# A change to a kernel

A Trainium2 kernel in raw Bass. Each change is traced through the code before it is run; then its result is given, and at the end why.

## The inputs

From the reference program:

~~~python
D_MODEL = 1024
BATCH = 1
SEQ = 512
DEPTH = 2
CHUNK = 64
EPS = 1e-6
D_RNN = 1536
RNN_BLOCKS = 16
BLOCK_W = D_RNN // RNN_BLOCKS
CONV_WIDTH = 4
LRU_C = 8.0
HEAD_DIM = 64
N_Q_HEADS = D_MODEL // HEAD_DIM
N_KV_HEADS = 2
GROUP = N_Q_HEADS // N_KV_HEADS
WINDOW = 128
WINDOW_CHUNKS = WINDOW // CHUNK
KEYS_PER_BLOCK = WINDOW_CHUNKS * CHUNK
NEG_INF = -1e30
D_FF = ((8 * D_MODEL // 3 + 255) // 256) * 256
kernel_name = "yoco_rglru_swa_sink_alibi_sandwich"
_drawn_inputs = setup_inputs
def setup_inputs(seed: int = 0) -> dict:
    key = jax.random.key(seed)
    ks = jax.random.split(key, 24)
    n_a = DEPTH // 2
    n_b = DEPTH - n_a
    f32 = jnp.float32
    nrm = lambda k, shape, fan: jax.random.normal(k, shape, f32) * fan ** -0.5
    gain = lambda k, shape: 1.0 + 0.05 * jax.random.normal(k, shape, f32)
    a0 = jax.random.uniform(ks[9], (n_a, D_RNN), f32, 0.9, 0.999)
    sig = a0 ** (1.0 / LRU_C)
    return {
        "x": jax.random.normal(ks[0], (BATCH, SEQ, D_MODEL), f32),
        "a_w_in": nrm(ks[1], (n_a, D_MODEL, 2 * D_RNN), D_MODEL),
        "a_conv_w": nrm(ks[2], (n_a, CONV_WIDTH, D_RNN), CONV_WIDTH),
        "a_conv_b": 0.01 * jax.random.normal(ks[3], (n_a, D_RNN), f32),
        "a_w_rg": nrm(ks[4], (n_a, RNN_BLOCKS, BLOCK_W, BLOCK_W), BLOCK_W),
        "a_b_rg": 0.01 * jax.random.normal(ks[5], (n_a, RNN_BLOCKS, BLOCK_W), f32),
        "a_w_ig": nrm(ks[6], (n_a, RNN_BLOCKS, BLOCK_W, BLOCK_W), BLOCK_W),
        "a_b_ig": 0.01 * jax.random.normal(ks[7], (n_a, RNN_BLOCKS, BLOCK_W), f32),
        "a_lam": jnp.log(sig / (1.0 - sig)),
        "a_w_out": nrm(ks[8], (n_a, D_RNN, D_MODEL), D_RNN),
        "kv_norm": gain(ks[10], (D_MODEL,)),
        "w_kv": nrm(ks[11], (D_MODEL, 2 * N_KV_HEADS * HEAD_DIM), D_MODEL),
        "b_w_q": nrm(ks[12], (n_b, D_MODEL, N_Q_HEADS * HEAD_DIM), D_MODEL),
        "b_sinks": jax.random.normal(ks[13], (n_b, N_Q_HEADS), f32),
        "b_w_o": nrm(ks[14], (n_b, N_Q_HEADS * HEAD_DIM, D_MODEL), N_Q_HEADS * HEAD_DIM),
        "ffn_w_gu": nrm(ks[15], (DEPTH, D_MODEL, 2 * D_FF), D_MODEL),
        "ffn_w_down": nrm(ks[16], (DEPTH, D_FF, D_MODEL), D_FF),
        "mix_pre": gain(ks[17], (DEPTH, D_MODEL)),
        "mix_post": gain(ks[18], (DEPTH, D_MODEL)),
        "ffn_pre": gain(ks[19], (DEPTH, D_MODEL)),
        "ffn_post": gain(ks[20], (DEPTH, D_MODEL)),
    }
def setup_inputs(seed=0):
    import zlib
    import numpy as np
    out = dict(_drawn_inputs(seed))
    spreads = {}
    factors = {'a_b_rg': 23.658, 'a_b_ig': 8.0}
    for name, (base, spread) in spreads.items():
        noise = np.random.default_rng([zlib.crc32(name.encode()), seed]).standard_normal(out[name].shape)
        drawn = base * np.exp(spread * noise) if base else spread * noise
        out[name] = __import__('jax').numpy.asarray(drawn.astype(out[name].dtype))
    for name, factor in factors.items():
        out[name] = (out[name] * factor).astype(out[name].dtype)
    return out
~~~

## The kernel

This version passes the check below. Parts that the changes do not touch are left out, as marked.

~~~python
import concourse.bass as bass
from concourse import mybir
from contextlib import ExitStack
F32 = mybir.dt.float32
F32R = mybir.dt.float32r
BF16 = mybir.dt.bfloat16
I32 = mybir.dt.int32
ALU = mybir.AluOpType
ACT = mybir.ActivationFunctionType
AX = mybir.AxisListType
P = 128
D, S, R, FF = 1024, 512, 1536, 2816
DC, RC, FC = D // P, R // P, FF // P
TC = S // P
BW = 96
HD, HEADS, CHUNK = 64, 16, 64
EPS = 1e-6
MASKED = 1e33
W_COLS = 1024
# ... lines 20 to 23 left out
T_KV = T_DN[0] + FC
T_K, T_V = T_KV, T_KV + 2
T_Q = T_KV + 2
Q_TILE = [T_KV + 1, T_KV + 3] + [T_Q + m for m in range(2, DC)]
T_O = T_Q + DC
# ... lines 29 to 31 left out
LAST_K = 4
RI_AT = [0, 256, 640 - 128]
# ... lines 34 to 36 left out
R_CONV_W, R_CONV_B, R_BRG, R_BIG, R_LAM, R_KV, R_Q, R_ROWS = 0, 48, 60, 72, 84, 96, 104, 112
START_PARTS = [(0, 0, 4), (0, 4, 8), (1, 0, 4), (1, 4, 8), (2, 0, 8), (3, 0, 8)]
PAIRS_H = HEADS // 2
# ... lines 40 to 50 left out
def raw_count(t):
    n = 0
    while t >= 0:
        n += 16 * dmas_of(t)
        t = raw_before(t)
    return n
# ... lines 57 to 65 left out
def trunk(nc, x, a_w_in, a_conv_w, a_conv_b, a_w_rg, a_b_rg, a_w_ig, a_b_ig, a_lam, a_w_out,
# ... lines 67 to 81 left out
    raw = sb("raw", [P, 4, W_COLS])
    w_hi = sb("w_hi", [P, 4, W_COLS], F32R)
    w_lo = sb("w_lo", [P, 4, W_COLS], F32R)
# ... lines 85 to 96 left out
    rnn = sb("rnn", [P, R_ROWS])
# ... lines 98 to 107 left out
    y_hi = sb("y_hi", [P, RC, S], F32R)
    y_lo = sb("y_lo", [P, RC, S], F32R)
# ... lines 110 to 113 left out
    t_i = sb("t_i", [P, 3, S])
# ... lines 115 to 117 left out
    gate = sb("gate", [P, 4, S], F32, at["work"])
# ... lines 119 to 135 left out
    v_diag = sb("v_diag", [P, 2 * TC, 2, CHUNK])
    v_hi = sb("v_hi", [P, 2 * TC, P], F32R)
# ... lines 138 to 157 left out
    with ExitStack() as ctx:
        ps = ctx.enter_context(nc.psum_tensor("ps", [P, 8, S], F32))
# ... lines 160 to 165 left out
        def turned_v(half):
            return bank(half).rearrange("p (c n) -> p c n", n=P)
        def sem(name):
            return ctx.enter_context(nc.semaphore(name))
# ... lines 170 to 174 left out
        raw_landed = [sem(f"raw_landed{s}") for s in range(4)]
# ... lines 176 to 187 left out
        raw_scaled = sem("raw_scaled")
        w_hi_ready = sem("w_hi_ready")
        w_lo_ready = sem("w_lo_ready")
        tiles_done = sem("tiles_done")
# ... lines 192 to 216 left out
        gelu_ready = sem("gelu_ready")
        state_ready = sem("state_ready")
        y_ready = sem("y_ready")
        yhi_ready = sem("yhi_ready")
        ylo_ready = sem("ylo_ready")
# ... lines 222 to 229 left out
        vdiag_ready = sem("vdiag_ready")
        khi_ready = sem("khi_ready")
        v_turned = sem("v_turned")
        vhi_ready = sem("vhi_ready")
# ... lines 234 to 256 left out
        def _(sp):
            def raw_free(t):
                if raw_before(t) >= 0:
                    sp.wait_ge(w_lo_ready, raw_before(t) + 1)
            def chunks(t, src):
                raw_free(t)
                dst = raw[:, t % 4, :].rearrange("p (k n) -> p k n", n=P)
                sp.dma_start(dst, src).then_inc(raw_landed[t % 4], 16)
            def rows(t, src):
                raw_free(t)
                sp.dma_start(raw[:, t % 4, :], src).then_inc(raw_landed[t % 4], 16)
# ... lines 268 to 271 left out
            def load_gates(t):
# ... lines 273 to 275 left out
                else:
                    sp.wait_ge(w_lo_ready, t - 8 + 1)
                for b, r0, n, k, p0 in ri_parts:
                    lo = RI_AT[k] + BW * b
                    sp.dma_start(ri_raw[p0:p0 + n, which, lo:lo + BW], rg_v[which][r0:r0 + n, b, g, :])\
                        .then_inc(ri_landed[which], 16)
            def load_gains(b):
                if b == 0:
                    sp.wait_ge(w_lo_ready, T_OUT)
                else:
                    sp.wait_ge(h_ready, TC * b)
                sp.dma_start(gpost[:, :], gain_post[b].broadcast_to([P, D])).then_inc(post_landed, 16)
                if b == 0 or b == 2:
                    if b == 2:
                        sp.wait_ge(hn_ready, TC)
                    sp.dma_start(gpre[:, :], gain_pre[b].broadcast_to([P, D])).then_inc(pre_landed, 16)
# ... lines 292 to 307 left out
            sp.dma_start(sinks_in[:, :], b_sinks[0:1, :].broadcast_to([P, HEADS])).then_inc(params_landed, 16)
# ... lines 309 to 317 left out
            def load_ffn(f):
# ... lines 319 to 322 left out
                for k in range(FC):
                    rows(T_DN[f] + k, dn_v[f][k])
            load_ffn(0)
            def load_queries(m):
                t = Q_TILE[m]
                raw_free(t)
                for g in range(2):
                    dst = raw[:, t % 4, :].rearrange("p (k n) -> p k n", n=P)[:, :, HD * g:HD * g + HD]
                    sp.dma_start(dst, q_v[:, :, g, m, :]).then_inc(raw_landed[t % 4], 16)
            chunks(T_K, kv_v[:, :, 0, :])
            load_queries(0)
            chunks(T_V, kv_v[:, :, 1, :])
            for m in range(1, DC):
                load_queries(m)
            for m in range(DC):
                t = T_O + m
                raw_free(t)
                for g in range(2):
                    sp.dma_start(raw[HD * g:HD * g + HD, t % 4, :], o_v[g, m, :, :]).then_inc(raw_landed[t % 4], 16)
# ... lines 342 to 347 left out
            for half in range(2):
                sp.wait_ge(h_ready, 4 * TC + half)
                cols = slice(half * S, half * S + S)
                sp.dma_start(out[0, S - P:S, cols], h[:, TC - 1, cols]).then_inc(out_stored, 16)
            sp.wait_ge(out_stored, 16 * (TC + 1))
        @block.gpsimd
        def _(pool):
# ... lines 355 to 361 left out
                                    pattern=[[-1, P]], channel_multiplier=1).then_inc(ident_ready, 1)
            nc.gpsimd.memset(ri_raw[:, :, :], 0.0).then_inc(zero_ready, 1)
            for n in range(HEADS):
                nc.gpsimd.memset(slopes[:, n:n + 1], -(2.0 ** (-8.0 * (n + 1) / HEADS)))
            nc.gpsimd.iota(dist_i[:, :], pattern=[[-1, WIN]], base=CHUNK, channel_multiplier=1)\
                .then_inc(consts_ready, 1)
# ... lines 368 to 407 stand in the diff
                if t >= T_END:
                    return
                if is_gate_tile(t):
                    which = t % 8 - R_TILE
                    act.wait_ge(ri_landed[which], 96 * (t // 8 + 1))
                elif T_KV <= t < T_O:
                    act.wait_ge(raw_scaled, scaled_index(t) + 1)
                else:
                    act.wait_ge(raw_landed[t % 4], raw_count(t))
                if t >= 4:
                    act.wait_ge(tiles_done, t - 3)
                if is_gate_tile(t):
                    nc.scalar.copy(w_hi[:, t % 4, 0:RI_COLS], ri_raw[:, t % 8 - R_TILE, :]).then_inc(w_hi_ready, 1)
                else:
                    nc.scalar.copy(w_hi[:, t % 4, :], raw[:, t % 4, :]).then_inc(w_hi_ready, 1)
# ... lines 423 to 427 left out
            def x_high(b, t):
                act.wait_ge(turned, TC * b + t + 1)
                nc.scalar.copy(x_hi[:, :, t * P:(t + 1) * P], turned_in(t)).then_inc(xhi_ready, 1)
# ... lines 431 to 437 left out
            def first_high(i):
                t, k0, k1 = START_PARTS[i]
                act.wait_ge(first_turned, i + 1)
                nc.scalar.copy(x_hi[:, k0:k1, t * P:(t + 1) * P], turned_in(t)[:, k0:k1, :]).then_inc(first_hi, 1)
            square_x(0)
            square_x(1)
            split_hi(0)
# ... lines 445 to 447 left out
            split_hi(1)
            square_x(3)
            first_high(4)
            split_hi(2)
# ... lines 452 to 454 left out
            def tanh_i(g):
                for j in range(3):
                    c = 3 * g + j
                    act.wait_ge(tiles_done, 8 * g + I_TILE + 1)
                    if g > 0:
                        act.wait_ge(ylo_ready, c - 2)
                    nc.scalar.activation(t_i[:, j, :], bank((12 * g + 9 + j) % 8), ACT.Tanh,
                                         bias=half_b[:, RC + c:RC + c + 1], scale=0.5).then_inc(ti_ready, 1)
            def tanh_r(g):
                for j in range(3):
# ... lines 465 to 467 left out
                    act.wait_ge(tiles_done, 8 * g + R_TILE + 1)
                    if g > 0:
                        act.wait_ge(state_ready, c - 2)
# ... lines 471 to 483 left out
            def xc_high(g, j):
                act.wait_ge(conv_ready, 3 * g + j + 1)
                nc.scalar.copy(xc_hi[:, j, :], xc[:, j, :]).then_inc(xchi_ready, 1)
            def gelu(g, j):
                c = 3 * g + j
                act.wait_ge(tiles_done, 8 * g + 3 + j + 1)
                if c >= 4:
                    act.wait_ge(y_ready, c - 3)
                nc.scalar.activation(gate[:, c % 4, :], bank((12 * g + 3 + j) % 8), ACT.Gelu_apprx_tanh)\
                    .then_inc(gelu_ready, 1)
            def y_high(g, j):
                c = 3 * g + j
                act.wait_ge(y_ready, c + 1)
                nc.scalar.copy(y_hi[:, c, :], t_i[:, j, :]).then_inc(yhi_ready, 1)
# ... lines 498 to 538 left out
            def boundary(b):
                n = last_tile[b]
                split_hi(n)
# ... lines 542 to 547 left out
                split_hi(n + 1)
                x_high(b, 1)
                split_hi(n + 2)
                pre(b, 2)
                split_hi(n + 3)
# ... lines 553 to 555 left out
                split_hi(n + 4)
                x_high(b, 3)
            boundary(0)
            def ffn(f):
                def silu(n):
                    act.wait_ge(tiles_done, T_GU[f] + 2 * n + 1)
                    nc.scalar.activation(hid_f[:, n, 1, :], bank(2 * n % 8), ACT.Silu).then_inc(silu_ready, 1)
                def hid_high(n):
                    act.wait_ge(hid_ready, FC * f + n + 1)
                    nc.scalar.copy(hid[:, n, 0, :], hid_f[:, n, 1, :]).then_inc(hidhi_ready, 1)
                for p in range(1, 2 * FC):
                    split_hi(T_GU[f] + p + 3)
# ... lines 568 to 571 left out
                for k in range(FC - LAST_K):
                    split_hi(T_DN[f] + k + 3)
# ... lines 574 to 577 left out
            act.wait_ge(tiles_done, T_KV + 1)
            act.wait_ge(kpad_ready, 1)
            nc.scalar.mul(k_hi[:, CHUNK:], bank(0), HD ** -0.5).then_inc(khi_ready, 1)
            split_hi(T_Q + 2)
            def q_high(m):
                act.wait_ge(tiles_done, Q_TILE[m] + 1)
                if m >= 2:
# ... lines 585 to 596 stand in the diff
                for j in js:
                    for g in range(2):
                        n = 2 * j + g
                        nc.scalar.activation(s_sb[:, m % 2, j, :, g, :], s_sb[:, m % 2, j, :, g, :], ACT.Exp,
                                             bias=sm[:, m % 2, 1, n:n + 1], accum_out=sm[:, m % 2, 3, n:n + 1])
                if js[-1] == TC - 1:
# ... lines 603 to 609 left out
            def p_high(m, odd):
                act.wait_ge(pt_ready, 2 * m + odd + 1)
                n = 4 * P - odd * CHUNK
                nc.scalar.copy(p_hi[:, odd, :, :].rearrange("p c n -> p (c n)")[:, 0:n], ps[:, odd, 0:n])\
                    .then_inc(phi_ready, 1)
            def o_high(m):
                act.wait_ge(o_ready, m + 1)
                nc.scalar.copy(o_hi[:, m, :], bank(3)).then_inc(ohi_ready, 1)
            for m in range(-1, PAIRS_H):
# ... lines 619 to 622 left out
                if m >= 0 and T_Q + m + 5 < T_O + 4:
                    split_hi(T_Q + m + 5)
                if m >= 0:
                    p_high(m, 0)
                    p_high(m, 1)
                if m + 1 < PAIRS_H:
                    exponentials(m + 1, [0, 1])
                if 0 <= m < PAIRS_H - 2:
# ... lines 631 to 636 stand in the diff
            boundary(2)
            ffn(1)
            split_hi(T_END - 1)
            for t in range(TC - 1):
                post(3, t)
            for half in range(2):
                act.wait_ge(last_acc, half + 1)
                nc.scalar.activation(junk[:, 0:S], bank(2 * TC - 2 + half), ACT.Square, scale=D ** -0.5,
# ... lines 645 to 653 left out
        def _(dve):
# ... lines 655 to 658 left out
            def split_lo(t):
                if t >= T_END:
                    return
                dve.wait_ge(w_hi_ready, t + 1)
                if t == 1:
                    dve.wait_ge(w_lo_ready, 1)
                if is_gate_tile(t):
                    v.tensor_tensor(w_lo[:, t % 4, 0:RI_COLS], ri_raw[:, t % 8 - R_TILE, :],
                                    w_hi[:, t % 4, 0:RI_COLS].bitcast(F32), ALU.subtract).then_inc(w_lo_ready, 1)
                else:
                    v.tensor_tensor(w_lo[:, t % 4, :], raw[:, t % 4, :], w_hi[:, t % 4, :].bitcast(F32), ALU.subtract)\
                        .then_inc(w_lo_ready, 1)
# ... lines 671 to 674 left out
            def x_low(b, t):
                dve.wait_ge(xhi_ready, TC * b + t + 1)
                cols = slice(t * P, (t + 1) * P)
                v.tensor_tensor(x_lo[:, :, cols], turned_in(t), x_hi[:, :, cols].bitcast(F32), ALU.subtract)\
                    .then_inc(xlo_ready, 1)
            def normalise_x(i):
# ... lines 681 to 688 left out
                v.scalar_tensor_tensor(out=work[:, t % 2, cols], in0=h[:, t, cols], scalar=r, in1=acc(3)[:, cols],
                                       op0=ALU.mult, op1=ALU.mult).then_inc(first_hn, 1)
            def first_low(i):
                t, k0, k1 = START_PARTS[i]
                dve.wait_ge(first_hi, i + 1)
                tok = slice(t * P, (t + 1) * P)
                v.tensor_tensor(x_lo[:, k0:k1, tok], turned_in(t)[:, k0:k1, :], x_hi[:, k0:k1, tok].bitcast(F32),
                                ALU.subtract).then_inc(first_lo, 1)
# ... lines 697 to 707 left out
            v.tensor_copy(rnn[:, :], ps[:, 3, 0:R_ROWS]).then_inc(rnn_ready, 1)
            dve.wait_ge(rnn_ready, 1)
            lam = rnn[:, R_LAM:R_LAM + RC]
            v.tensor_scalar(sp_t[:, 3, :], lam, -1.0, 0.0, ALU.mult, ALU.max)
            then(v.tensor_scalar(sp_t[:, 2, :], lam, -1.0, None, ALU.mult))
            v.tensor_tensor(sp_t[:, 0, :], sp_t[:, 2, :], lam, ALU.max).then_inc(lam_abs, 1)
            split_lo(3)
            def parameters():
                v.tensor_scalar(half_b[:, :], rnn[:, R_BRG:R_BRG + 2 * RC], 0.5, None, ALU.mult)
# ... lines 717 to 719 left out
                then(v.tensor_tensor(sp_t[:, 1, :], sp_t[:, 1, :], sp_t[:, 0, :], ALU.mult))
                then(v.tensor_tensor(sp_t[:, 2, :], sp_t[:, 1, :], sp_t[:, 1, :], ALU.mult))
                then(v.tensor_scalar(sp_t[:, 0, :], sp_t[:, 2, :], 1.0 / 15, 1.0 / 13, ALU.mult, ALU.add))
                for n in (11, 9, 7, 5, 3, 1):
                    then(v.tensor_tensor(sp_t[:, 0, :], sp_t[:, 0, :], sp_t[:, 2, :], ALU.mult))
                    then(v.tensor_scalar(sp_t[:, 0, :], sp_t[:, 0, :], 1.0 / n, None, ALU.add))
                then(v.tensor_tensor(sp_t[:, 0, :], sp_t[:, 0, :], sp_t[:, 1, :], ALU.mult))
                then(v.tensor_scalar(sp_t[:, 0, :], sp_t[:, 0, :], 2.0, None, ALU.mult))
                then(v.tensor_tensor(sp_t[:, 0, :], sp_t[:, 0, :], sp_t[:, 3, :], ALU.add))
                v.tensor_scalar(sp2[:, :], sp_t[:, 0, :], 2.0, None, ALU.mult)
                v.tensor_scalar(sp4[:, :], sp_t[:, 0, :], -4.0, None, ALU.mult)
# ... lines 731 to 735 left out
                then(v.tensor_scalar(dist_n[:, :], dist[:, 1, :], -1.0, None, ALU.mult))
                then(v.tensor_tensor(dist[:, 1, :], dist[:, 1, :], dist_n[:, :], ALU.max))
                v.memset(dist[0:CHUNK, 1, 2 * CHUNK:], MASKED)
                then(v.memset(dist[CHUNK:P, 1, 0:CHUNK], MASKED))
                v.tensor_copy(dist[:, 0, :], dist[:, 1, :])
                then(v.tensor_copy(dist[:, 2, :], dist[:, 1, :]))
                v.memset(dist[:, 0, 0:CHUNK], MASKED).then_inc(params_ready, 1)
            def with_gate(g):
                for j in range(3):
                    dve.wait_ge(ti_ready, 3 * g + j + 1)
                    v.scalar_tensor_tensor(out=t_i[:, j, :], in0=t_i[:, j, :], scalar=1.0, in1=xc[:, j, :],
                                           op0=ALU.add, op1=ALU.mult).then_inc(gated_xc, 1)
            def recurrence(g, j):
                c = 3 * g + j
                dve.wait_ge(roots_ready, c + 1)
                v.scalar_tensor_tensor(out=t_u[:, j, :], in0=e_u[:, j, :], scalar=1.0, in1=t_u[:, j, :],
                                       op0=ALU.add, op1=ALU.mult)
                then(v.scalar_tensor_tensor(out=root[j], in0=e_u[:, j, :], scalar=1.0, in1=root[j],
                                            op0=ALU.add, op1=ALU.mult))
                v.tensor_scalar(t_u[:, j, :], t_u[:, j, :], -1.0, 1.0, ALU.mult, ALU.add)
# ... lines 756 to 761 stand in the diff
                dve.wait_ge(tiles_done, 8 * g + j + 1)
                if g > 0:
                    dve.wait_ge(gated_xc, c - 2)
                tap = R_CONV_W + RC * 3 + c
                then(v.tensor_scalar(xc[:, j, :], src, rnn[:, tap:tap + 1], rnn[:, R_CONV_B + c:R_CONV_B + c + 1],
                                     ALU.mult, ALU.add))
                for back in (1, 2, 3):
                    tap = R_CONV_W + RC * (3 - back) + c
                    ins = v.scalar_tensor_tensor(out=xc[:, j, back:], in0=src[:, 0:S - back], scalar=rnn[:, tap:tap + 1],
                                                 in1=xc[:, j, back:], op0=ALU.mult, op1=ALU.add)
# ... lines 772 to 775 left out
            def xc_low(g, j):
                dve.wait_ge(xchi_ready, 3 * g + j + 1)
                v.tensor_tensor(xc_lo[:, j, :], xc[:, j, :], xc_hi[:, j, :].bitcast(F32), ALU.subtract)\
                    .then_inc(xclo_ready, 1)
            for g in range(5):
                t = 8 * g
                if g > 0:
                    split_lo(t + 3)
                split_lo(t + 4)
# ... lines 785 to 790 left out
                split_lo(t + 5)
                if g < 4:
                    conv(g, 1)
                    xc_low(g, 0)
                split_lo(t + 6)
                if g < 4:
                    conv(g, 2)
# ... lines 798 to 812 stand in the diff
                if t == 0:
                    dve.wait_ge(post_landed, 16 * (b + 1))
                then(v.scalar_tensor_tensor(out=work[:, 0, :], in0=acc(t), scalar=r, in1=gpost[:, :], op0=ALU.mult,
                                            op1=ALU.mult))
                v.tensor_tensor(h[:, t, :], h[:, t, :], work[:, 0, :], ALU.add).then_inc(h_ready, 1)
            def after_pre(b, t):
# ... lines 819 to 821 left out
                if b == 1:
                    v.tensor_scalar(work[:, 1, :], h[:, t, :], r, None, ALU.mult).then_inc(hn_ready, 1)
# ... lines 824 to 826 left out
                v.scalar_tensor_tensor(out=work[:, 1, :], in0=h[:, t, :], scalar=r, in1=gpre[:, :], op0=ALU.mult,
                                       op1=ALU.mult).then_inc(hn_ready, 1)
            def boundary(b):
                n = last_tile[b]
                split_lo(n)
# ... lines 832 to 838 left out
                split_lo(n + 1)
                after_pre(b, 2)
                split_lo(n + 2)
                after_post(b, 3)
                x_low(b, 2)
                split_lo(n + 3)
                after_pre(b, 3)
                split_lo(n + 4)
                x_low(b, 3)
            boundary(0)
            def ffn(f):
                def gated(n):
                    dve.wait_ge(tiles_done, T_GU[f] + 2 * n + 2)
                    dve.wait_ge(silu_ready, FC * f + n + 1)
                    v.tensor_tensor(hid_f[:, n, 1, :], hid_f[:, n, 1, :], bank(2 * n % 8 + 1), ALU.mult)\
                        .then_inc(hid_ready, 1)
                def hid_low(n):
                    dve.wait_ge(hidhi_ready, FC * f + n + 1)
                    v.tensor_tensor(hid[:, n, 1, :], hid_f[:, n, 1, :], hid[:, n, 0, :].bitcast(F32), ALU.subtract)\
                        .then_inc(hidlo_ready, 1)
                for p in range(1, 2 * FC):
                    split_lo(T_GU[f] + p + 3)
# ... lines 861 to 863 left out
                        hid_low(p // 2 - 1)
                for k in range(FC - LAST_K):
                    split_lo(T_DN[f] + k + 3)
                    if k == 0:
                        gated(FC - 1)
                    if k == 1:
# ... lines 870 to 875 stand in the diff
            def q_low(m):
# ... lines 877 to 888 stand in the diff
                for g in range(2):
                    head = m + PAIRS_H * g
                    src = ps[:, 4 + 2 * pair + g, 0:2 * WIN].rearrange("p (c w) -> p c w", w=CHUNK)
                    into = s_sb[:, m % 2, js, :, :, :].rearrange("p j c g w -> p (j c) g w")[:, :, g, :]
                    away = dist[:, pair:pair + 2, :].rearrange("p j (c w) -> p (j c) w", w=CHUNK)
                    ins = v.scalar_tensor_tensor(out=into, in0=away, scalar=slopes[:, head:head + 1], in1=src,
                                                 op0=ALU.mult, op1=ALU.add)
                ins.then_inc(s_read, 1)
            def row_max(m):
# ... lines 898 to 903 left out
                v.tensor_scalar(sm[:, b, 1, :], sm[:, b, 0, :], -1.0, None, ALU.mult)
                v.tensor_tensor(sm[:, b, 2, :], sink, sm[:, b, 0, :], ALU.subtract).then_inc(max_ready, 1)
            def divided(m):
# ... lines 907 to 911 left out
                for j in range(TC):
                    ins = v.tensor_scalar(s_sb[:, b, j, :, 0, :], s_sb[:, b, j, :, 0, :], sm[:, b, 5, 2 * j:2 * j + 1], None,
                                          ALU.mult)
                ins.then_inc(p0_ready, 1)
            def p_low(m, odd):
                dve.wait_ge(phi_ready, 2 * m + odd + 1)
                n = 4 * P - odd * CHUNK
                v.tensor_tensor(p_lo[:, odd, :, :].rearrange("p c n -> p (c n)")[:, 0:n], ps[:, odd, 0:n],
                                p_hi[:, odd, :, :].rearrange("p c n -> p (c n)")[:, 0:n].bitcast(F32), ALU.subtract)\
                    .then_inc(plo_ready, 1)
            def o_low(m):
                dve.wait_ge(ohi_ready, m + 1)
                v.tensor_tensor(o_lo[:, m, :], bank(3), o_hi[:, m, :].bitcast(F32), ALU.subtract).then_inc(olo_ready, 1)
# ... lines 925 to 935 stand in the diff
                    o_low(m - 1)
                if m + 1 < PAIRS_H:
                    biased(m + 1, 0)
                    biased(m + 1, 1)
                    if m + 2 < PAIRS_H:
                        row_max(m + 1)
                p_low(m, 0)
                p_low(m, 1)
                if m + 2 == PAIRS_H:
# ... lines 945 to 952 stand in the diff
            ffn(1)
            split_lo(T_END - 1)
            for t in range(TC - 1):
                after_post(3, t)
            for half in range(2):
                dve.wait_ge(last_sq, half + 1)
                cols = slice(half * S, half * S + S)
                v.tensor_tensor(work[:, 1, cols], bank(2 * TC - 2 + half), gpost[:, cols], ALU.mult)\
# ... lines 961 to 963 left out
            for half in range(2):
                cols = slice(half * S, half * S + S)
                v.scalar_tensor_tensor(out=h[:, TC - 1, cols], in0=work[:, 1, cols], scalar=r, in1=h[:, TC - 1, cols],
                                       op0=ALU.mult, op1=ALU.add).then_inc(h_ready, 1)
        @block.tensor
        def _(pe):
# ... lines 970 to 973 left out
            def tile_ready(t):
                pe.wait_ge(w_lo_ready, t + 1)
            def columns(t, b, ks=range(DC), tok=slice(0, S)):
                for k in ks:
                    cols = slice(k * P, k * P + P)
                    ins = products(ps[:, b, tok], w_hi[:, t % 4, cols], w_lo[:, t % 4, cols], x_hi[:, k, tok],
                                   x_lo[:, k, tok], k == 0, k == DC - 1)
                return ins
            def rows(t, tok, hi, lo, first, final, halves=(0, 1)):
                for half in halves:
                    n = slice(half * S, half * S + S)
                    nc.tensor.matmul(bank(2 * tok + half), hi, w_hi[:, t % 4, n], start=first, stop=False)
                    nc.tensor.matmul(bank(2 * tok + half), hi, w_lo[:, t % 4, n], start=False, stop=False)
                for half in halves:
                    n = slice(half * S, half * S + S)
                    ins = nc.tensor.matmul(bank(2 * tok + half), lo, w_hi[:, t % 4, n], start=False, stop=final)
                return ins
            def turn(b, t, src):
                pe.wait_ge(hn_ready, TC * b + t + 1)
                for k in range(DC):
                    ins = nc.tensor.transpose(turned_in(t)[:, k, :], src[:, k * P:(k + 1) * P], ident[:, :])
                ins.then_inc(turned, 1)
            def token_half(b, i, first_tile, half):
                t = first_tile + i
                if half == 0:
                    tile_ready(t)
                pe.wait_ge(xlo_ready, TC * b + 2 * half + 2)
# ... lines 1001 to 1008 stand in the diff
                        if k == 0:
                            bank_free(t)
                        tok = slice(t * P, (t + 1) * P)
                        ins = rows(first_tile + k, t, hi(k)[:, tok], lo(k)[:, tok], k == 0, False)
                    ins.then_inc(tiles_done, 1)
            def drain(b, t, ks, first_tile, n_tiles, hi, lo, k_ready):
                tok = slice(t * P, (t + 1) * P)
                for k in ks:
                    if t == 0:
                        tile_ready(first_tile + k)
                        k_ready(k)
                    ins = rows(first_tile + k, t, hi(k)[:, tok], lo(k)[:, tok], False, k == n_tiles - 1)
                    if t == TC - 1:
                        ins.then_inc(tiles_done, 1)
                    if k == n_tiles - 1:
                        if t == TC - 1:
                            pe.wait_ge(tiles_done, first_tile + n_tiles)
# ... lines 1026 to 1028 left out
            def boundary(b, first_tile, n_tiles, hi, lo, k_ready):
                k0 = n_tiles - LAST_K
                args = (first_tile, n_tiles, hi, lo, k_ready)
                drain(b, 0, range(k0, n_tiles), *args)
                drain(b, 1, range(k0, n_tiles), *args)
                if b == 3:
                    drain(b, 2, range(k0, n_tiles), *args)
                    for half in range(2):
                        tok = slice(S - P, S)
                        for k in range(k0, n_tiles):
                            ins = rows(first_tile + k, TC - 1, hi(k)[:, tok], lo(k)[:, tok], False, k == n_tiles - 1,
# ... lines 1040 to 1044 left out
                drain(b, 2, range(k0 + 2, n_tiles), *args)
                drain(b, 3, range(k0, k0 + 2), *args)
                turn(b, 1, work[:, 1, :])
                drain(b, 3, range(k0 + 2, n_tiles), *args)
                t = first_tile + n_tiles
                token_half(b, 0, t, 0)
                turn(b, 2, work[:, 1, :])
                token_half(b, 1, t, 0)
                token_half(b, 2, t, 0)
                turn(b, 3, work[:, 1, :])
# ... lines 1055 to 1061 stand in the diff
                ins = nc.tensor.matmul(bank(6 + half), ones_row[:, :], gain_row[:, half * S:half * S + S], start=True,
                                       stop=True)
            ins.then_inc(gain_spread, 1)
            def first_turn(i):
                t, k0, k1 = START_PARTS[i]
                pe.wait_ge(first_hn, i + 1)
                for k in range(k0, k1):
                    ins = nc.tensor.transpose(turned_in(t)[:, k, :], work[:, t % 2, k * P:(k + 1) * P], ident[:, :])
                ins.then_inc(first_turned, 1)
            def first_half(i):
                tile_ready(i)
                for part in range(2):
                    pe.wait_ge(first_lo, 3 + part)
                    columns(i, i, range(4 * part, 4 * part + 4), slice(0, S // 2))
# ... lines 1076 to 1083 left out
            nc.tensor.transpose(ps[:, 3, 0:R_ROWS], r_rows[0:R_ROWS, :], ident[0:R_ROWS, 0:R_ROWS]).then_inc(rows_ready, 1)
            pe.wait_ge(first_lo, 6)
            for i in range(3):
                columns(i, i, tok=slice(S // 2, S)).then_inc(tiles_done, 1)
            def gate_bank_free(n, g):
# ... lines 1089 to 1095 left out
                sem_of = [conv_ready, gelu_ready, tr_ready, ti_ready][j // 3]
                pe.wait_ge(sem_of, 3 * before + j % 3 + 1)
            def block_gates(g, which):
                t = 8 * g + R_TILE + which
                tile_ready(t)
                if which == 0:
                    pe.wait_ge(xclo_ready, 3 * g + 3)
                for m in range(3):
# ... lines 1104 to 1106 left out
                    for k in ks:
                        cols = slice(RI_AT[k] + P * m, RI_AT[k] + P * m + P)
                        ins = products(bank(n % 8), w_hi[:, t % 4, cols], w_lo[:, t % 4, cols],
                                       xc_hi[:, k, :], xc_lo[:, k, :], k == ks[0], k == ks[-1])
                ins.then_inc(tiles_done, 1)
            for g in range(4):
                for p in range(6):
                    if g == 0 and p < 3:
                        continue
                    tile_ready(8 * g + p)
                    gate_bank_free(12 * g + p, g)
                    columns(8 * g + p, (12 * g + p) % 8).then_inc(tiles_done, 1)
                block_gates(g, 0)
                block_gates(g, 1)
            def out_bank_free(t):
                if t == 0:
                    pe.wait_ge(gelu_ready, RC)
                elif t == 1:
                    pe.wait_ge(tr_ready, RC)
                else:
                    pe.wait_ge(ti_ready, RC - 2 if t == 2 else RC)
# ... lines 1128 to 1134 stand in the diff
                for n in range(2, FC):
                    if n >= 4:
                        pe.wait_ge(hid_ready, FC * f + n - 3)
                    for u in range(2):
                        t = T_GU[f] + 2 * n + u
                        tile_ready(t)
                        columns(t, 2 * n % 8 + u).then_inc(tiles_done, 1)
# ... lines 1142 to 1147 left out
                down(2 * f + 1, *args, [2, 3, 0, 1], gu_bank_free, hid_ready_for)
                boundary(2 * f + 1, *args, hid_ready_for)
            ffn(0)
            def turn_v():
                pe.wait_ge(vdiag_ready, 1)
                for half in range(2):
                    for c in range(4):
                        src = v_diag[:, 4 * half + c, :, :].rearrange("p g n -> p (g n)")
                        ins = nc.tensor.transpose(turned_v(half)[:, c, :], src, ident[:, :])
                    ins.then_inc(v_turned, 1)
            def scores(m):
# ... lines 1159 to 1163 left out
                for pair in range(2):
                    for j in (2 * pair, 2 * pair + 1):
                        qs, keys = slice(j * P, (j + 1) * P), slice(j * P, j * P + WIN)
                        for n, (a, k) in enumerate(((q_hi, k_hi), (q_hi, k_lo), (q_lo, k_hi))):
                            for g in range(2):
                                head = slice(HD * g, HD * g + HD)
                                into = ps[:, 4 + 2 * pair + g, (j % 2) * WIN:(j % 2) * WIN + WIN]
                                ins = nc.tensor.matmul(into, a[head, m % 2, qs], k[head, keys], start=n == 0, stop=n == 2)
                    ins.then_inc(s_ready, 1)
            def queries(m, ks):
                if ks[0] == 0:
                    tile_ready(Q_TILE[m])
                    if m > 2:
                        pe.wait_ge(qlo_ready, m)
                ins = columns(Q_TILE[m], Q_BANK[m], ks)
                if ks[-1] == DC - 1:
                    ins.then_inc(tiles_done, 1)
            def turn_p(m):
# ... lines 1182 to 1188 left out
                def turn_part(c, rows, j, part):
                    n = rows.stop - rows.start
                    col = (c // 2) * P + (CHUNK if n == CHUNK and rows.start == 0 else 0)
                    src = s_sb[rows, b, j, part, :, :].rearrange("p g w -> p (g w)")
                    return nc.tensor.transpose(ps[:, c % 2, col:col + n], src, ident[rows, rows])
                for j in range(TC):
                    ins = turn_part(2 * j + 1, slice(CHUNK, P), j, 2)
                ins.then_inc(pt_half, 1)
                for j in range(TC):
                    ins = turn_part(2 * j, slice(0, P), j, 1)
                ins.then_inc(pt_ready, 1)
                pe.wait_ge(pt_half, m + 1)
                for j in range(1, TC):
                    ins = turn_part(2 * j - 1, slice(0, CHUNK), j, 0)
                ins.then_inc(pt_ready, 1)
            def values(m):
                if m > 0:
                    pe.wait_ge(olo_ready, m)
                for odd in range(2):
                    pe.wait_ge(plo_ready, 2 * m + odd + 1)
                    for i in range(TC):
                        c = 2 * i + odd
                        n = min(P, S - c * CHUNK)
                        into = ps[:, 3, c * CHUNK:c * CHUNK + n]
                        nc.tensor.matmul(into, v_hi[:, c, :], p_hi[:, odd, i, 0:n], start=c == 0, stop=False,
                                         skip_group_check=True)
                        nc.tensor.matmul(into, v_hi[:, c, :], p_lo[:, odd, i, 0:n], start=False, stop=False,
                                         skip_group_check=True)
                        ins = nc.tensor.matmul(into, v_lo[:, c, :], p_hi[:, odd, i, 0:n], start=False, stop=bool(odd),
                                               skip_group_check=True)
                ins.then_inc(o_ready, 1)
            def o_rows(k, t, halves=(0, 1)):
# ... lines 1221 to 1226 stand in the diff
            scores(1)
            turn_p(0)
            queries(2, range(5, DC))
            values(0)
            for m in range(1, PAIRS_H - 2):
                scores(m + 1)
                queries(m + 2, range(0, 5))
                turn_p(m)
                queries(m + 2, range(5, DC))
                values(m)
            m = PAIRS_H - 2
            scores(m + 1)
            turn_p(m)
            pe.wait_ge(s_read, 2 * PAIRS_H)
            pe.wait_ge(olo_ready, 4)
            for k in range(DC - LAST_K):
                tile_ready(T_O + k)
                o_rows(k, 2)
            values(m)
            for k in range(DC - LAST_K):
                o_rows(k, 3)
            turn_p(m + 1)
            pe.wait_ge(qlo_ready, PAIRS_H)
            for k in range(DC - LAST_K):
# ... lines 1251 to 1254 left out
            o_args = (T_O, DC, lambda k: o_hi[:, k, :], lambda k: o_lo[:, k, :])
            for k in range(DC - LAST_K):
                o_rows(k, 0)
                if k == 0:
                    o_ready_for(DC - 1)
                o_rows(k, 1, (1,)).then_inc(tiles_done, 1)
# ... lines 1261 to 1278 left out
~~~

## The check

Each version is built for the chip and then run in the instruction-level simulator with its race detector on. The run must end, and the outputs must be finite and agree with the reference within bounds. A version can fail by a data race, a semaphore race, a deadlock, NaN or inf, wrong values, a read of memory that it has not written, or a refusal by the build. The simulator fills memory that was never written with NaN and refuses most reads of bytes that still belong to an earlier tile. The race detector takes semaphore waits and drains, with what follows from them, as order. Queue order serves between TensorE's matmuls and transposes, except in the row-tile case below; on another engine it does not order a compute instruction's write after an earlier compute instruction's read, whatever the distance. It also counts as data races, when nothing orders them, two engines on one PSUM bank and 32-partition quadrant, reads included; two matmuls from different row tiles of one tiling mode into one bank and quadrant; and two Pool instructions in which different Q7 cores both read or both write the same 16 partitions, the cores being counted from each operand's start partition. A wait on an engine's compute instruction covers its earlier compute instructions. Most reads of SBUF or PSUM bytes last written under another tensor's name are refused, padding included.

## Change 1, to the kernel above

~~~diff
--- before.py
+++ after.py
@@ -368,40 +368,18 @@
             pool.wait_ge(w_hi_ready, 1)
             nc.gpsimd.tensor_tensor(w_lo[:, 0, :], raw[:, 0, :], w_hi[:, 0, :].bitcast(F32), ALU.subtract)\
                 .then_inc(w_lo_ready, 1)
-            for c in range(RC):
-                j = c % 3
-                pool.wait_ge(gelu_ready, c + 1)
-                pool.wait_ge(state_ready, c + 1)
-                nc.gpsimd.tensor_tensor(t_i[:, j, :], t_i[:, j, :], gate[:, c % 4, :], ALU.mult).then_inc(y_ready, 1)
-                pool.wait_ge(yhi_ready, c + 1)
-                nc.gpsimd.tensor_tensor(y_lo[:, c, :], t_i[:, j, :], y_hi[:, c, :].bitcast(F32), ALU.subtract)\
-                    .then_inc(ylo_ready, 1)
             def scale_rows(t):
                 pool.wait_ge(raw_landed[t % 4], raw_count(t))
                 col = R_KV if t in (T_K, T_V) else R_Q
                 tile = raw[:, t % 4, :].rearrange("p (k n) -> p k n", n=P)
                 gains = rnn[:, col:col + DC].rearrange("p (k o) -> p k o", o=1).broadcast_to([P, DC, P])
                 nc.gpsimd.tensor_tensor(tile, tile, gains, ALU.mult).then_inc(raw_scaled, 1)
-            def split_lo(t):
-                pool.wait_ge(w_hi_ready, t + 1)
-                nc.gpsimd.tensor_tensor(w_lo[:, t % 4, :], raw[:, t % 4, :], w_hi[:, t % 4, :].bitcast(F32),
-                                        ALU.subtract).then_inc(w_lo_ready, 1)
             for t in range(T_KV, T_Q + 2):
                 scale_rows(t)
             pool.wait_ge(acc_ready, 2 * TC)
             nc.gpsimd.memset(v_diag[:, :, :, :], 0.0)
             nc.gpsimd.memset(k_hi[:, 0:CHUNK].bitcast(F32), 0.0)
             nc.gpsimd.memset(k_lo[:, 0:CHUNK].bitcast(F32), 0.0).then_inc(kpad_ready, 1)
-            scale_rows(T_Q + 2)
-            scale_rows(T_Q + 3)
-            pool.wait_ge(w_lo_ready, T_Q + 2)
-            split_lo(T_Q + 2)
-            split_lo(T_Q + 3)
-            scale_rows(T_Q + 4)
-            for t in range(T_Q + 4, T_O + 4):
-                split_lo(t)
-                if t + 1 < T_O:
-                    scale_rows(t + 1)
         @block.scalar
         def _(act):
             def split_hi(t):
@@ -585,12 +563,11 @@
                     act.wait_ge(s_ready, 2 * (m - 2) + 2)
                 nc.scalar.copy(q_hi[:, m % 2, :], bank(Q_BANK[m])).then_inc(qhi_ready, 1)
             q_high(0)
-            split_hi(T_Q + 3)
-            split_hi(T_Q + 4)
             q_high(1)
-            for half in range(2):
-                act.wait_ge(v_turned, half + 1)
-                nc.scalar.copy(v_hi[:, 4 * half:4 * half + 4, :], turned_v(half)).then_inc(vhi_ready, 1)
+            def v_high():
+                for half in range(2):
+                    act.wait_ge(v_turned, half + 1)
+                    nc.scalar.copy(v_hi[:, 4 * half:4 * half + 4, :], turned_v(half)).then_inc(vhi_ready, 1)
             def exponentials(m, js):
                 if js[0] == 0:
                     act.wait_ge(max_ready, m + 1)
@@ -631,6 +608,10 @@
                     q_high(m + 2)
                 if m + 1 < PAIRS_H:
                     exponentials(m + 1, [2, 3])
+                if m == -1:
+                    v_high()
+                    split_hi(T_Q + 3)
+                    split_hi(T_Q + 4)
             o_high(PAIRS_H - 1)
             for t in range(T_O + 4, T_O + DC - 1):
                 split_hi(t)
@@ -756,6 +737,16 @@
                 then(v.tensor_tensor(root[j], root[j], t_i[:, j, :], ALU.mult))
                 v.tensor_tensor_scan(t_i[:, j, :], t_u[:, j, :], root[j], 0.0, ALU.mult, ALU.add)\
                     .then_inc(state_ready, 1)
+            def gated_state(g, j):
+                c = 3 * g + j
+                dve.wait_ge(gelu_ready, c + 1)
+                dve.wait_ge(state_ready, c + 1)
+                v.tensor_tensor(t_i[:, j, :], t_i[:, j, :], gate[:, c % 4, :], ALU.mult).then_inc(y_ready, 1)
+            def y_low(g, j):
+                c = 3 * g + j
+                dve.wait_ge(yhi_ready, c + 1)
+                v.tensor_tensor(y_lo[:, c, :], t_i[:, j, :], y_hi[:, c, :].bitcast(F32), ALU.subtract)\
+                    .then_inc(ylo_ready, 1)
             def conv(g, j):
                 c = 3 * g + j
                 src = bank((12 * g + j) % 8)
@@ -798,15 +789,22 @@
                     xc_low(g, 1)
                 if g > 0:
                     recurrence(g - 1, 0)
+                    gated_state(g - 1, 0)
                 split_lo(t + 7)
                 if g < 4:
                     xc_low(g, 2)
                 if g > 0:
+                    y_low(g - 1, 0)
                     recurrence(g - 1, 1)
+                    gated_state(g - 1, 1)
                 split_lo(t + 8)
                 if g > 0:
+                    y_low(g - 1, 1)
                     recurrence(g - 1, 2)
+                    gated_state(g - 1, 2)
                 split_lo(t + 9)
+                if g > 0:
+                    y_low(g - 1, 2)
                 split_lo(t + 10)
             def after_post(b, t):
                 r = reciprocal(post_at(b, t))
@@ -870,6 +868,13 @@
                         hid_low(FC - 1)
             ffn(0)
             boundary(1)
+            def scale_rows(t):
+                dve.wait_ge(raw_landed[t % 4], raw_count(t))
+                tile = raw[:, t % 4, :].rearrange("p (k n) -> p k n", n=P)
+                gains = rnn[:, R_Q:R_Q + DC].rearrange("p (k o) -> p k o", o=1).broadcast_to([P, DC, P])
+                v.tensor_tensor(tile, tile, gains, ALU.mult).then_inc(raw_scaled, 1)
+            dve.wait_ge(raw_scaled, 4)
+            scale_rows(T_Q + 2)
             dve.wait_ge(khi_ready, 1)
             v.scalar_tensor_tensor(out=k_lo[:, CHUNK:], in0=bank(0), scalar=HD ** -0.5, in1=k_hi[:, CHUNK:].bitcast(F32),
                                    op0=ALU.mult, op1=ALU.subtract).then_inc(klo_ready, 1)
@@ -877,12 +882,8 @@
                 dve.wait_ge(qhi_ready, m + 1)
                 v.tensor_tensor(q_lo[:, m % 2, :], bank(Q_BANK[m]), q_hi[:, m % 2, :].bitcast(F32), ALU.subtract)\
                     .then_inc(qlo_ready, 1)
+            scale_rows(T_Q + 3)
             q_low(0)
-            dve.wait_ge(tiles_done, T_V + 1)
-            for g in range(2):
-                head = slice(HD * g, HD * g + HD)
-                ins = v.tensor_copy(v_diag[head, :, g, :], ps[head, 2, :].rearrange("p (c n) -> p c n", n=CHUNK))
-            ins.then_inc(vdiag_ready, 1)
             def biased(m, pair):
                 dve.wait_ge(s_ready, 2 * m + pair + 1)
                 js = slice(2 * pair, 2 * pair + 2)
@@ -925,11 +926,20 @@
             biased(0, 0)
             biased(0, 1)
             row_max(0)
+            dve.wait_ge(tiles_done, T_V + 1)
+            for g in range(2):
+                head = slice(HD * g, HD * g + HD)
+                ins = v.tensor_copy(v_diag[head, :, g, :], ps[head, 2, :].rearrange("p (c n) -> p c n", n=CHUNK))
+            ins.then_inc(vdiag_ready, 1)
+            split_lo(T_Q + 2)
             q_low(1)
             for half in range(2):
                 dve.wait_ge(vhi_ready, half + 1)
                 v.tensor_tensor(v_lo[:, 4 * half:4 * half + 4, :], turned_v(half),
                                 v_hi[:, 4 * half:4 * half + 4, :].bitcast(F32), ALU.subtract).then_inc(v_ready, 1)
+            split_lo(T_Q + 3)
+            scale_rows(T_Q + 4)
+            scale_rows(T_Q + 5)
             for m in range(PAIRS_H):
                 divided(m)
                 if m >= 1:
@@ -945,8 +955,10 @@
                     row_max(m + 1)
                 if m + 2 < PAIRS_H:
                     q_low(m + 2)
+                split_lo(T_Q + 4 + m)
+                if T_Q + 6 + m < T_O:
+                    scale_rows(T_Q + 6 + m)
             o_low(PAIRS_H - 1)
-            dve.wait_ge(w_lo_ready, T_O + 4)
             for t in range(T_O + 4, T_O + DC - 1):
                 split_lo(t)
             boundary(2)
@@ -1001,8 +1013,18 @@
                 ins = columns(t, i, tok=slice(half * S // 2, (half + 1) * S // 2))
                 if half == 1:
                     ins.then_inc(tiles_done, 1)
-            def down(b, first_tile, n_tiles, hi, lo, order, bank_free, k_ready):
-                for k in range(n_tiles - LAST_K):
+            def down(b, first_tile, n_tiles, hi, lo, order, bank_free, k_ready, ahead=0):
+                for t in (order if ahead else []):
+                    bank_free(t)
+                    for k in range(ahead):
+                        if t == order[0]:
+                            tile_ready(first_tile + k)
+                            k_ready(k)
+                        tok = slice(t * P, (t + 1) * P)
+                        ins = rows(first_tile + k, t, hi(k)[:, tok], lo(k)[:, tok], k == 0, False)
+                        if t == order[-1]:
+                            ins.then_inc(tiles_done, 1)
+                for k in range(ahead, n_tiles - LAST_K):
                     tile_ready(first_tile + k)
                     k_ready(k)
                     for t in order:
@@ -1055,7 +1077,10 @@
                 token_half(b, 3, t, 0)
                 token_half(b, 0, t, 1)
                 token_half(b, 1, t, 1)
-                token_half(b, 2, t, 1)
+                if b == 1:
+                    columns(t + 2, 2, range(5), slice(S // 2, S))
+                else:
+                    token_half(b, 2, t, 1)
             pe.wait_ge(ident_ready, 1)
             pe.wait_ge(gain_landed, 16)
             for half in range(2):
@@ -1128,7 +1153,7 @@
             def y_ready_for(k):
                 pe.wait_ge(ylo_ready, k + 1)
             out_args = (T_OUT, RC, lambda k: y_hi[:, k, :], lambda k: y_lo[:, k, :])
-            down(0, *out_args, [0, 1, 2, 3], out_bank_free, y_ready_for)
+            down(0, *out_args, [0, 1, 2, 3], out_bank_free, y_ready_for, 3)
             boundary(0, *out_args, y_ready_for)
             def ffn(f):
                 token_half(2 * f, 3, T_GU[f], 1)
@@ -1221,6 +1246,7 @@
                 tok = slice(t * P, (t + 1) * P)
                 return rows(T_O + k, t, o_hi[:, k, tok], o_lo[:, k, tok], k == 0, False, halves)
             scores(0)
+            columns(T_V, 2, range(5, DC), slice(S // 2, S)).then_inc(tiles_done, 1)
             token_half(1, 3, T_KV, 1)
             turn_v()
             queries(2, range(0, 5))
~~~

### Trace

1. The hunks in order.
- Pool loses the `y_ready`/`ylo_ready` loop, its `split_lo`, and `scale_rows` from T_Q+2 on. It keeps four scalings, T_KV..T_Q+1.
- ACT: `split_hi(T_Q + 3)` and `split_hi(T_Q + 4)` and the v_hi copies move to the end of trip m = -1.
- DVE gains `gated_state` and `y_low` (t_i, gate, y_hi, y_lo).
- DVE gate loop: calls to them beside `recurrence`.
- DVE gains `scale_rows` (raw, rnn, raw_scaled) after `boundary(1)`.
- DVE: the v_diag copy moves from after `q_low(0)` to after `row_max(0)`, with weight-tile splits and scalings placed around it.
- DVE attention loop: `split_lo(T_Q + 4 + m)` and `scale_rows(T_Q + 6 + m)` at the end of each trip. The wait `w_lo_ready, T_O + 4` goes.
- PE `down` gains `ahead`, used as 3 for the output projection.
- PE `boundary(1)` does five of eight k of T_V's second half. The rest follows `scores(0)` and increments tiles_done.

2. Numbers. T_Q = T_KV+2 and T_O = T_Q+8 = T_KV+10. Q_TILE = T_KV+1, T_KV+3, then T_Q+2..T_Q+7. Each split of tile t raises w_lo_ready to t+1, and `tile_ready(t)` waits for t+1.

3. y path. `gated_state` waits `gelu_ready` and `state_ready` c+1, so its read of t_i after the scan is ordered. `y_low` waits `yhi_ready` c+1, and ACT's `y_high` waited `y_ready` c+1. `tanh_i` waits `ylo_ready, c - 2` before rewriting t_i[j], and `gelu` waits `y_ready, c - 3` before rewriting gate slot c%4. Those waits cover the new engine. All operands are SBUF float tensors, legal on VectorE. ACT's order among `y_high`, `gelu` and splits (lines 498 to 538) is left out, so a cycle there can be neither shown nor excluded.

4. `ahead=3`: does the accumulation still start once per bank? For each t, k = 0 has `k == 0` true and k = 1, 2 false. The main loop then begins at k = 3, where `bank_free` is skipped, but it was called at the top for every t. tiles_done is raised three times, at t = 3, one per tile, in tile order. Three tiles occupy three of four weight slots. `split_hi` of tile 36 now needs tiles_done 33, which comes only after `out_bank_free(3)`, hence ti_ready 12. `tanh_i` for c = 11 needs ylo_ready 9, and `y_low(2, 2)` in DVE trip g = 3 gives it. Whether ACT issues that split before the last tanh is in omitted lines.

5. Split T_V columns. `columns(t + 2, 2, range(5), ...)` starts at k = 0, and `columns(T_V, 2, range(5, DC), ...)` stops at k = 7. Does anything between clear bank 2's bits? `scores(0)` writes `ps[:, 4 + 2 * pair + g, ...]`, banks 4 to 7 only. The first half's data stays, since a start flag clears bits and not data, as the Trainium skill's PSUM page states. The omitted xlo wait is already met by `token_half(b, 0, t, 1)`, which waits for the same value. tiles_done still counts T_KV, T_KV+1, T_V, T_KV+3.

6. Scaling handover. Could a wait on raw_scaled be met by the wrong engine? `dve.wait_ge(raw_scaled, 4)` puts every DVE increment after Pool's four. Tiles scaled on DVE: T_Q+2, T_Q+3, T_Q+4, T_Q+5, then T_Q+6 (m = 0) and T_Q+7 (m = 1). Each once, in order. raw is filled under `raw_landed`, and rnn is DVE's own, made complete by `rnn_ready`.

7. Prologue, by hand. DVE does k_lo, then T_Q+3's scaling (its load needs w_lo_ready T_KV+2, given in `boundary(1)`), then `q_low(0)`, and waits s_ready. PE runs `scores(0)`, the T_V rest, then `token_half`. ACT's `q_high(1)` needs tiles_done T_KV+4, which PE reaches without v_diag. DVE then does `row_max(0)`, v_diag and `split_lo(T_Q + 2)`, whose w_hi came before `q_high(0)`. ACT does `exponentials(0)` and `v_high` after `turn_v`. `split_hi(T_Q + 4)` needs raw_scaled 7, which DVE gives after `split_lo(T_Q + 3)`. The prologue moves on.

8. Middle trips. ACT trip m issues `split_hi(T_Q + m + 5)`, needing tiles_done T_Q+m+2, that is query m+1, done by PE a trip earlier. PE trip m runs `queries(m + 2, ...)`, needing tile T_Q+m+2, split by DVE at the end of trip m-2. For m = 2 that is T_Q+4, split at the end of m = 0. These advance. ACT's last such split is m = 6, T_Q+11 = T_O+3.

9. Last trips: who splits T_O+3, and when? DVE's `split_lo(T_Q + 4 + m)` gives at the end of m = 6 tile T_Q+10 = T_O+2, so w_lo_ready is T_O+3. Tile T_O+3 comes only at the end of m = 7. PE, for m = PAIRS_H - 2 = 6, issues `scores(7)`, `turn_p(6)`, then

`for k in range(DC - LAST_K): tile_ready(T_O + k)`

with k = 0..3, and only after that `values(m)`, which is `values(6)`. At k = 3 it waits for w_lo_ready T_O+4.

10. Can DVE reach the end of trip 7 without `values(6)`? Trip 7 begins `divided(7)`, then `o_low(m - 1)` = `o_low(6)`, which waits `ohi_ready` 7. ACT's `o_high(6)` waits `o_ready` 7. Only `values` raises `o_ready`, once per call, so the seventh is `values(6)`. PE is parked before it at tile T_O+3. DVE is in order, so `split_lo(T_O + 3)` stays behind `o_low(6)`. In the old code Pool did that split, and Pool never waited for o. No other engine now raises w_lo_ready. The cycle closes: PE waits DVE, DVE waits ACT, ACT waits PE.

11. Does trip 6 finish, so that this is the place? `p_low(6, ...)` needs `turn_p(6)`, which precedes the k loop, and `o_low(5)` needs `values(5)`. `biased(7, ...)` needs `scores(7)`, also earlier. So trip 6 can complete, but if it did not, the run would be stopped all the same.

12. Weighing. The moved y work and scaling carry their waits, and no unordered access was found in the printed lines. The split of T_O+3 placed behind `o_low(6)` is a circular wait on every schedule, since only in-order queues and fixed counts enter it. An earlier stall in the omitted ACT lines would be the same kind. The forecast is that the run stops late in attention, with PE waiting for w_lo_ready T_O+4.

Verdict before the run: it deadlocks (chance of passing: 3 in 100).

### Result

The version deadlocked.

~~~text
DeadlockException: Deadlock detected!
simulate(): machine quiescent with 35 timeline(s) still parked — deadlock:
  core 0 I-1572: parked on SemWait { wait: SyncWait { sync_type: semaphore, id: 185, ant_name: Some("o_ready"), wait_mode: sem_ge_imm, wait_value: Some(7), wait_reg: None }, receive_overhead_ns: 8 }
  core 0 I-3072: parked on SemWait { wait: SyncWait { sync_type: semaphore, id: 186, ant_name: Some("ohi_ready"), wait_mode: sem_ge_imm, wait_value: Some(7), wait_reg: None }, receive_overhead_ns: 7 }
[cut]
~~~

## Trying a fix

Steps 9 and 10 found this fault: `o_ready` 7 is ACT's wait in `o_high(6)`, `ohi_ready` 7 DVE's in `o_low(6)`. PE's wait lies in the cut part. `split_lo(T_Q + 4 + m)` at m = 7 must move ahead of `o_low(6)`; the end of trip 6 serves.

~~~diff
--- before.py
+++ after.py
@@ -956,5 +956,8 @@
                 if m + 2 < PAIRS_H:
                     q_low(m + 2)
-                split_lo(T_Q + 4 + m)
+                if m + 1 < PAIRS_H:
+                    split_lo(T_Q + 4 + m)
+                if m + 2 == PAIRS_H:
+                    split_lo(T_O + 3)
                 if T_Q + 6 + m < T_O:
                     scale_rows(T_Q + 6 + m)
~~~

ACT's `split_hi(T_O + 3)` opens trip 6 and needs only tiles_done T_O, which query 7 gives in PE's trip 5. DVE can then raise w_lo_ready to T_O+4 without `values(6)`, so PE leaves its k loop. Each tile is still split once and in order, and the tiles_done wait behind w_hi covers the reused w_lo slot. A race hidden by the stop, or a left-out line near the end, is the remaining risk. Chance of passing: 85 in 100.

The patched version passed the check.

The run confirms that the late split was the only stop: the patched version passes, though it was not run on a chip. The patch cures the fault, adds no wait, gives up no part of the change, and no other printed place needs mending.

The forecast's "needs only tiles_done T_O" is false: `split_hi` waits for `raw_landed` too. That this split "opens trip 6", and that PE's wait "lies in the cut part", were guesses: lines 619 to 622, which stand before the split in ScalarE's trip, are left out, and the message as printed shows no wait for `w_lo_ready`.

## Why change 1 failed

The rule is that an in-order engine cannot supply an item from behind a wait which that item must first release. It comes from the code's waits, with the Trainium skill's PSUM page: the VectorE and ScalarE queues are strict FIFO and matmuls start in program order. Before the change, a separate queue, Pool's, kept the split clear of VectorE's attention trips. A chip would hang too; not run.

The trace in hindsight. The forecast was right. Steps 9 and 10 decided it, by the trip index at which the last tile is split and the count of `values` calls.

Step 10 has one false sentence: "No other engine now raises w_lo_ready". Pool still raises it once, for tile 0 (`w_lo[:, 0, :]`); this does not touch the cycle.

Step 7's `w_lo_ready` and `raw_scaled` counts rested on `raw_before` and `scaled_index`, which are left out. Steps 3 and 4 left ScalarE's order in lines 498 to 538 open; the stop late in attention, and then the pass of the patched version, settle that nothing stalled there. The pass showed no second fault.

To carry over. When work moves from one engine's queue into another's, check for each item, the last one above all, that its consumer does not wait for it before producing something that the receiving engine, directly or through other engines, waits for ahead of that item.
